# A change to a kernel

A Trainium2 kernel in Tile. Each change is traced through the code before it is run; then its result is given, and at the end why.

## The inputs

From the reference program:

~~~python
D_MODEL = 1024
BATCH = 1
SEQ = 2048
DEPTH = 1
D_MIX = D_MODEL
ATT_HEADS = 8
HEAD_DIM = 64
D_ATT = ATT_HEADS * HEAD_DIM
D_CONV = D_MIX - D_ATT
DILATED_PATTERNS = ((128, 1), (512, 4), (2048, 16))
ROPE_THETA = 500000.0
ROT_DIM = HEAD_DIM // 4
CONV_WIDTH = 31
N_MEM = 256
XATT_HEADS = 4
XATT_HEAD_DIM = D_MODEL // XATT_HEADS
D_FF = 4 * D_MODEL
D_IN = 3 * D_ATT + 2 * D_CONV
EPS = 1e-6
NEG_INF = -1e30
kernel_name = "hybrid_dilated_swa_conformer_encoder"
_drawn_inputs = setup_inputs
def setup_inputs(seed: int = 0) -> dict:
    key = jax.random.key(seed)
    ks = jax.random.split(key, 20)
    f32 = jnp.float32
    def w(k, shape, fan_in):
        return jax.random.normal(k, shape, f32) * (fan_in ** -0.5)
    def gain(k, shape):
        return 1.0 + 0.02 * jax.random.normal(k, shape, f32)
    return {
        "x": jax.random.normal(ks[0], (BATCH, SEQ, D_MODEL), f32),
        "mem": jax.random.normal(ks[1], (BATCH, N_MEM, D_MODEL), f32),
        "norm_mix_g": gain(ks[2], (DEPTH, D_MODEL)),
        "w_in": w(ks[3], (DEPTH, D_MODEL, D_IN), D_MODEL),
        "conv_w": w(ks[4], (DEPTH, CONV_WIDTH, D_CONV), CONV_WIDTH),
        "conv_b": 0.02 * jax.random.normal(ks[5], (DEPTH, D_CONV), f32),
        "conv_ln_g": gain(ks[6], (DEPTH, D_CONV)),
        "conv_ln_b": 0.02 * jax.random.normal(ks[7], (DEPTH, D_CONV), f32),
        "w_out": w(ks[8], (DEPTH, D_MIX, D_MODEL), D_MIX),
        "norm_x_g": gain(ks[9], (DEPTH, D_MODEL)),
        "norm_mem_g": gain(ks[10], (DEPTH, D_MODEL)),
        "w_xq": w(ks[11], (DEPTH, D_MODEL, D_MODEL), D_MODEL),
        "w_xk": w(ks[12], (DEPTH, D_MODEL, D_MODEL), D_MODEL),
        "w_xv": w(ks[13], (DEPTH, D_MODEL, D_MODEL), D_MODEL),
        "w_xo": w(ks[14], (DEPTH, D_MODEL, D_MODEL), D_MODEL),
        "norm_mlp_g": gain(ks[15], (DEPTH, D_MODEL)),
        "w_up": w(ks[16], (DEPTH, D_MODEL, D_FF), D_MODEL),
        "w_down": w(ks[17], (DEPTH, D_FF, D_MODEL), D_FF),
        "norm_final_g": gain(ks[18], (D_MODEL,)),
    }
def setup_inputs(seed=0):
    import zlib
    import numpy as np
    out = dict(_drawn_inputs(seed))
    spreads = {}
    factors = {'norm_mix_g': 5.658,
     'conv_b': 3.518,
     'conv_ln_g': 5.356,
     'conv_ln_b': 6.51,
     'norm_x_g': 8.0,
     'norm_mem_g': 8.0,
     'norm_mlp_g': 9.89,
     'norm_final_g': 8.463}
    for name, (base, spread) in spreads.items():
        noise = np.random.default_rng([zlib.crc32(name.encode()), seed]).standard_normal(out[name].shape)
        drawn = base * np.exp(spread * noise) if base else spread * noise
        out[name] = __import__('jax').numpy.asarray(drawn.astype(out[name].dtype))
    for name, factor in factors.items():
        out[name] = (out[name] * factor).astype(out[name].dtype)
    return out
~~~

## The kernel

This version passes the check below. Parts that the changes do not touch are left out, as marked.

~~~python
import math
from contextlib import ExitStack
from itertools import chain, islice
import numpy as np
import concourse.bass as bass
from concourse import mybir
from concourse.masks import make_identity
F32 = mybir.dt.float32
F32R = mybir.dt.float32r
F16 = mybir.dt.float16
BF16 = mybir.dt.bfloat16
I32 = mybir.dt.int32
AF = mybir.ActivationFunctionType
ALU = mybir.AluOpType
AX = mybir.AxisListType
PSUM = bass.MemoryType.PSUM
DRAM = bass.MemoryType.DRAM
P = 128
S = 2048
D = 1024
H = 8
HD = 64
DATT = 512
DCONV = 512
CW = 31
NMEM = 256
XH = 4
DFF = 4096
EPS = 1e-6
BIG = 1e30
KC = D // P
NG = S // 512
PADI = 16
ROW = 66
VW = 130
VR = 8 * VW
GV = {"mix": 0, "x": 8, "mlp": 16, "final": 24, "conv_b": 32, "ln_g": 36, "ln_b": 40}
def f(ap):
    return ap.bitcast(F32)
def hybrid_layer(ctx, tc, A, out):
    nc = tc.nc
    ACT, DVE, POOL, PE = nc.scalar, nc.vector, nc.gpsimd, nc.tensor
    def pool(name, space=None, stack=ctx, side="left"):
        kw = {"reuse_waits": "tile", "side": side} if space is None else {"space": space}
        return stack.enter_context(tc.tile_pool(name=name, bufs=1, **kw))
    def dma(o, i, q=None):
        (q or nc.sync).dma_start(o, i)
    dr = pool("dram", DRAM)
    top = pool("top", side="right")
    top.tile([P, 296], F32, name="tpad")
# ... lines 51 to 54 left out
    def ps(kind, name, shape=(P, 512), dtype=F32):
        if isinstance(banks[kind], str):
            kind = banks[kind]
        n = turn.get(kind, 0)
        turn[kind] = n + 1
        return psp.tile(list(shape), dtype, tag=f"bank{banks[kind][n % len(banks[kind])]}", name=name)
    last = {}
    def after(stack, *names):
        for nm in names:
            if nm in last:
                stack.enter_context(tc.issue_after(last[nm].ins))
    def pinned(gen, *names):
        while True:
            with ExitStack() as st:
                after(st, *names)
                if next(gen, st) is st:
                    return
            yield
    def weave(main, *sides):
        due = [0.0] * len(sides)
        for _ in main:
            for i, (side, rate) in enumerate(sides):
                due[i] += rate
                while due[i] >= 1:
                    due[i] -= 1
                    next(side, None)
    def drain(*gens):
        for g in gens:
            for _ in g:
                pass
    kscr = dr.tile([2, HD, H, 16, 160], F32R, name="kscr")
    qscr = dr.tile([2, HD, H, S], F32R, name="qscr")
    qfar = dr.tile([2, HD, H, 16, P], F32R, name="qfar")
    vtok = dr.tile([H // 2, 256 + S + 256, 2 * VW], F16, name="vtok")
    uscr = [dr.tile([P, 2080], F32, name=f"uscr{c}") for c in range(4)]
    xscr = [dr.tile([P, S], F32, name=f"xscr{k}") for k in range(KC)]
    cscr = [dr.tile([P, S], F32, name=f"cscr{c}") for c in range(4)]
    oscr = [dr.tile([S, 2 * ROW], F32, name=f"oscr{p}_1") for p in range(4)]
    ofar = [dr.tile([2, S, ROW], F32, name=f"oscr{p}_2") for p in range(4)]
    cath = [dr.tile([P, S], F32R, name=f"cath{k}") for k in range(KC)]
    catl = [dr.tile([P, S], F32R, name=f"catl{k}") for k in range(KC)]
    ascr = dr.tile([XH // 2, P, KC, 2 * NMEM], F32, name="ascr")
    bscr = dr.tile([KC, P, KC, P], F32, name="bscr")
    dscr = dr.tile([7, 4, P, 4, 256], F32, name="dscr")
    ident = cst.tile([P, P], F32, name="ident")
    make_identity(nc, ident)
    ones = cst.tile([P, 4], F32, name="ones")
    DVE.memset(ones, 1.0)
    zero = cst.tile([P, 64], F32, name="zero")
    DVE.memset(zero, 0.0)
    mhalf = cst.tile([P, 1], F32, name="mhalf")
    DVE.memset(mhalf, -0.5)
    gv = cst.tile([P, 64], F32, name="gv")
    gm = cst.tile([P, 8], F32, name="gm")
    vinv = cst.tile([P, 4], F32, name="vinv")
    vmul = cst.tile([P, 4], F32, name="vmul")
    cw = cst.tile([P, 4, 32], F32, name="cw")
    rmem = cst.tile([P, 4], F32, name="rmem")
    cst.tile([P, 56], F32, name="cpad")
    lin = ExitStack()
    def setup0():
        mvec = t2("mvec", F32, (8, P))
        dma(mvec, A["norm_mem_g"][0].rearrange("(k p) -> k p", p=P))
        pm = ps("c", "pmvec")
        PE.transpose(pm[:, 0:8], mvec, ident[0:8, 0:8])
        ACT.copy(gm, pm[:, 0:8])
    def setup():
# ... lines 122 to 124 left out
        for nm, key in (("norm_mix_g", "mix"), ("norm_x_g", "x"), ("norm_mlp_g", "mlp"),
                        ("conv_b", "conv_b"), ("conv_ln_g", "ln_g"), ("conv_ln_b", "ln_b")):
            v = A[nm][0].rearrange("(k p) -> k p", p=P)
            dma(vecs[GV[key]:GV[key] + v.shape[0], :], v)
        dma(vecs[GV["final"]:GV["final"] + 8, :], A["norm_final_g"].rearrange("(k p) -> k p", p=P))
        dma(cwn[0:CW, :], A["conv_w"][0])
        pv = ps("c", "pvec")
# ... lines 132 to 136 left out
    def gain(key, k):
        if key == "mem":
            return gm[:, k:k + 1]
        c = GV[key] + k
        return gv[:, c:c + 1]
    def rstd_col(dst, ss_ps, n, stat):
        v = stat.tile([P, 8], F32, tag="st_v", name="st_v", bufs=2)
        t = stat.tile([P, 8], F32, tag="st_t", name="st_t", bufs=2)
        DVE.tensor_scalar(v[:, :n], ss_ps, 1.0 / D, EPS, op0=ALU.mult, op1=ALU.add)
        newton_rsqrt(dst, v[:, :n], t[:, :n])
    def newton_rsqrt(dst, v, t):
        POOL.tensor_tensor(dst, v, mhalf.to_broadcast([P, v.shape[1]]), op=ALU.pow)
        DVE.tensor_tensor(t, dst, dst, op=ALU.mult)
        DVE.scalar_tensor_tensor(t, t, -0.5, v, op0=ALU.mult, op1=ALU.mult)
        DVE.scalar_tensor_tensor(dst, t, 1.5, dst, op0=ALU.add, op1=ALU.mult)
    def bcast_rows(dst_ps, col, n):
        for j in range(n):
            PE.transpose(dst_ps[:, j * P:(j + 1) * P], col[:, j:j + 1].to_broadcast([P, P]), ident)
    def wsplit2(wp, raw, name, bufs=2, shape=(P, 8, P), lo_eng=None):
        hi = wp.tile(list(shape), F32R, tag="whi", name=f"whi_{name}", bufs=bufs)
        lo = wp.tile(list(shape), F32R, tag="wlo", name=f"wlo_{name}", bufs=bufs)
        ACT.copy(hi, raw)
        (lo_eng or DVE).tensor_tensor(lo, raw, f(hi), op=ALU.subtract)
        return hi, lo
    def wcols(w, c0, n=P, rows=None):
        v = w.rearrange("(k p) m -> p k m", p=P)
        return v[:, :, c0:c0 + n] if rows is None else v[:, rows[0]:rows[1], c0:c0 + n]
    def mm3(o, lh, ll, rh, rl, first, end, more=False):
        PE.matmul(o, lh, rh, start=first, stop=False, skip_group_check=more)
        PE.matmul(o, lh, rl, start=False, stop=False, skip_group_check=more)
        last["pe"] = PE.matmul(o, ll, rh, start=False, stop=end, skip_group_check=more)
    w_in, w_out = A["w_in"][0], A["w_out"][0]
    w_xq, w_xk, w_xv, w_xo = (A[n][0] for n in ("w_xq", "w_xk", "w_xv", "w_xo"))
    w_up, w_down = A["w_up"][0], A["w_down"][0]
    def conv_load(c, n, alloc):
        u = alloc("u", (P, 542), f"cu{c}_{n}")
        dma(u, uscr[c][:, 512 * n:512 * n + 542])
        return u
    def conv_unit(c, n, alloc, u):
        acc = alloc("acc", (P, 512), f"cacc{c}_{n}")
        DVE.tensor_scalar(acc, u[:, 0:512], cw[:, c, 0:1], gain("conv_b", c), op0=ALU.mult, op1=ALU.add)
        for t in range(1, CW):
            DVE.scalar_tensor_tensor(acc, u[:, t:t + 512], cw[:, c, t:t + 1], acc, op0=ALU.mult, op1=ALU.add)
            if t % 4 == 0:
                yield
        dma(cscr[c][:, 512 * n:512 * (n + 1)], acc)
        yield
# ... lines 184 to 190 left out
        sm = alloc("sum", F32, f"lsum{n}")
        q = alloc("q", F32, f"lq{n}")
        col = [alloc(f"col{i}", F32, f"lcol{n}{i}", (P, 4)) for i in range(3)]
        def colsum(key):
            pc = ps("c", f"lps{n}{key}")
            for j in range(4):
                last["pe"] = PE.matmul(pc[:, j:j + 1], sm[:, j * P:(j + 1) * P], ones[:, 0:1], start=True, stop=True)
            return pc[:, 0:4]
        DVE.tensor_tensor(sm, cs[0], cs[1], op=ALU.add)
        DVE.tensor_tensor(sm, sm, cs[2], op=ALU.add)
        DVE.tensor_tensor(sm, sm, cs[3], op=ALU.add)
# ... lines 202 to 236 left out
    wp = pool("weights")
# ... lines 238 to 240 left out
    XH_ = {}
    XL_ = {}
    def xpool(part, i, n, name, shape=(P, 2, 512), dtype=F32R):
        return xna[n].tile(list(shape), dtype, tag=f"x{part}{i}", name=name)
    def xtiles(n):
        for i in range(KC // 2):
            for part, dst in (("h", XH_), ("l", XL_)):
                t = xpool(part, i, n, f"x{part}{i}_{n}")
                dst[2 * i, n], dst[2 * i + 1, n] = t[:, 0], t[:, 1]
    def load_nat(sp, src, name, bufs=10):
        t = [sp.tile([P, 512], F32, tag="nat", name=f"{name}_{e}", bufs=bufs) for e in range(2)]
        for e in range(2):
            dma(t[e], src[:, 512 * e:512 * e + 512])
        return t
    def nat_cols(t, k):
        return t[k // 4][:, (k % 4) * P:(k % 4 + 1) * P]
    def sumsq(sp, t, ss, j, n):
        for e in range(2):
            q = sp.tile([P, 512], BF16, tag="junk", name="junk", bufs=1)
            ACT.activation(q, t[e], AF.Square, accum_out=ss[:, n * e + j:n * e + j + 1])
    def rstd_nat(sp, nat, name):
        n = len(nat)
        ss = sp.tile([P, 8], F32, tag="ss", name=f"ss{name}", bufs=2)
        for j in range(n):
            sumsq(sp, nat[j], ss, j, n)
        r = sp.tile([P, 4], F32, tag="rs", name=f"rs{name}", bufs=2)
        DVE.tensor_tensor(ss[:, 0:n], ss[:, 0:n], ss[:, n:2 * n], op=ALU.add)
        rstd_col(r[:, 0:n], ss[:, 0:n], n, sp)
        return r
    def xprep(sp, n):
# ... lines 271 to 275 left out
        rbs = sp.tile([P, 512], F32, tag="rbs", name=f"rbs{n}", bufs=1)
        ACT.copy(rbs, rb)
        yield
        for k in range(KC):
# ... lines 280 to 282 left out
            xt = sp.tile([P, 512], F32, tag="xt", name=f"xts{n}_{k}", bufs=2)
            DVE.tensor_copy(xt, pt)
            dma(xscr[k][:, 512 * n:512 * (n + 1)], xt)
            xv = sp.tile([P, 512], F32, tag="xv", name=f"xv{n}_{k}", bufs=2)
# ... lines 287 to 290 left out
    def t2(name, dtype=F32, shape=(P, 512)):
        return lp.tile(list(shape), dtype, tag="t2", name=name, bufs=8)
    def memory(sp):
# ... lines 294 to 311 left out
        rbm = sp.tile([P, 2, NMEM], F32, tag="rbm", name="rbm")
# ... lines 313 to 316 left out
        def wtiles(name, shape=(P, 8, P)):
            i = cnt[0] % 4
            cnt[0] += 1
            if i < 2:
                return [wp.tile(list(shape), dt, tag=t, name=f"m{t}_{name}", bufs=2)
                        for t, dt in (("raw", F32), ("whi", F32R), ("wlo", F32R))]
            return [xpool(q, j, 2, f"m{q}{j}_{name}", shape, dt)
                    for q, j, dt in (("h", i - 2, F32), ("h", i, F32R), ("l", i, F32R))]
        def split(src, name, shape=(P, 8, P)):
            raw, hi, lo = wtiles(name, shape)
            dma(raw, src)
            ACT.copy(hi, raw)
            DVE.tensor_tensor(lo, raw, f(hi), op=ALU.subtract)
            return hi, lo
        def proj(w, name, th, tl):
            for j in range(KC):
                wh, wl = split(wcols(w, j * P), f"{name}{j}")
                pt = ps("mm", f"p{name}{j}")[:, 0:256]
                for k in range(KC):
                    mm3(pt, wh[:, k, :], wl[:, k, :], mh[k // 4][:, k % 4, :], ml[k // 4][:, k % 4, :],
                        k == 0, k == KC - 1)
                hv, lv = th[j // 4][:, j % 4, :], tl[j // 4][:, j % 4, :]
                ACT.copy(hv, pt)
                DVE.tensor_tensor(lv, pt, f(hv), op=ALU.subtract)
                yield
        def ttiles(name):
            return [[xpool(q, 2 + i, 3, f"t{q}{name}{i}", (P, 4, NMEM)) for i in range(2)] for q in "hl"]
# ... lines 344 to 395 left out
    def run(gens, steps):
        live = list(zip(gens, steps))
        while live:
            for g in list(live):
                for _ in range(g[1]):
                    if next(g[0], live) is live:
                        live.remove(g)
                        break
    def linear(wh, wl, n):
        pt = ps("mm", "lin")
        drain(linear_steps(pt, wh, wl, n))
        return pt
    def linear_steps(pt, wh, wl, n):
        for k in range(KC):
            mm3(pt, wh[:, k, :], wl[:, k, :], XH_[k, n], XL_[k, n], k == 0, k == KC - 1)
            if k < KC - 1:
                yield
    def pipeline(*units):
        next(units[0])
        next(units[0])
        if len(units) > 1:
            next(units[1])
        for i, u in enumerate(units):
            if i + 1 < len(units):
                next(units[i + 1])
            if i + 2 < len(units):
                next(units[i + 2])
            yield from u
    def glu(c, ns, fine=False):
        sig = {}
        def unit(x, c0):
            raw = wp.tile([P, 8, P], F32, tag="raw", name=f"raw_{x}{c}{ns[0]}", bufs=2)
# ... lines 428 to 445 left out
    def vscale():
        for pr in range(4):
# ... lines 448 to 457 left out
            with ExitStack() as st:
# ... lines 459 to 462 left out
                v = top.tile([P, 4], F32, tag="vs", name=f"vs{pr}", bufs=2)
# ... lines 464 to 470 left out
    def lin_v(g, ns):
        raws = []
        for e in range(2):
            raws.append(wp.tile([P, 8, P], F32, tag="raw", name=f"raw_v{g}{e}", bufs=2))
            dma(raws[e], wcols(w_in, 2 * DATT + 256 * g + P * e))
        yield
        wh = lbv.tile([P, 8, 256], F32R, tag="wvh", name=f"wvh{g}{ns[0]}")
        wl = lbv.tile([P, 8, 256], F32R, tag="wvl", name=f"wvl{g}{ns[0]}")
        for e, raw in enumerate(raws):
# ... lines 480 to 488 left out
        for t in range(4 * ns[0], 4 * ns[-1] + 4):
# ... lines 490 to 494 left out
            st = lbv.tile([P, 4, VW], F16, tag="vst", name=f"vst{g}_{t}", bufs=6)
# ... lines 496 to 503 left out
    def segs(c):
        o, p = [], 0
        while p < P:
            h, d = divmod(c * P + p, 48)
            m = min(48 - d, P - p)
            o.append((p, h, 16 + d, m))
            p += m
        return o
    def lin_qk(isq, c):
# ... lines 513 to 515 left out
        raw = wp.tile([P, 8, P], F32, tag="raw", name=f"raw_{nm}", bufs=2)
        if c == "r":
# ... lines 518 to 521 left out
            hi = wp.tile([P, 8, P], F32R, tag="whi", name=f"whi_{nm}", bufs=2)
            lo = wp.tile([P, 8, P], F32R, tag="wlo", name=f"wlo_{nm}", bufs=2)
# ... lines 524 to 534 left out
        def rope(n):
            t = []
            for i in range(2 if c == "r" else 0):
                t.append(t2(f"rope{i}_{nm}{n}"))
                dma(t[i], A["rope"][i, :, 512 * n:512 * (n + 1)])
            return t
        nxt = rope(0)
        yield
        def store(d, t, tail, q=None):
            if c != "r":
                for p, h, d0, m in segs(c):
                    dma(f(d[(slice(d0, d0 + m), h) + tail]), f(t[p:p + m]), q)
            else:
                v = d[(slice(0, 16), slice(0, H)) + tail]
                dma(f(v.rearrange("d h s -> (d h) s" if len(tail) == 1 else "d h r i -> (d h) r i")), f(t), q)
        w = 64 if isq else 80
        for n in range(NG):
            hf = n // 2
            i0 = 0 if isq or hf else PADI
            if n % 2 == 0:
                far = [lbk.tile([P, 16, 80], F32R, tag=f"st{x}", name=f"st{x}_{nm}{hf}", bufs=2)[:, :, 0:w] for x in "hl"]
# ... lines 556 to 575 left out
            if isq:
                o = t2(f"qh_{nm}{n}", F32R)
                l = lbk.tile([P, 512], F32R, tag="ql", name=f"ql_{nm}{n}", bufs=3)
# ... lines 579 to 593 left out
    def ln_tiles(pl):
        def alloc(role, dtype, name, shape=(P, 512)):
            if role[:3] == "col":
                return pl.tile(list(shape), F32, tag="cl_" + role, name=name)
            if role[:2] == "cs":
                return pl.tile(list(shape), F32, tag="u" if role[2] < "2" else "acc", name=name, bufs=2)
            return pl.tile(list(shape), dtype, tag="vr", name=name, bufs=2)
        return alloc
    def conv_units(pl, n, cs=(0, 1, 2, 3), ahead=True):
        def alloc(role, shape, name):
            return pl.tile(list(shape), F32, tag=role, name=name, bufs=2)
        u = conv_load(cs[0], n, alloc)
        yield
        yield
        for i, c in enumerate(cs):
            nxt = conv_load(cs[i + 1], n, alloc) if ahead and i + 1 < len(cs) else None
            yield from conv_unit(c, n, alloc, u)
            u = nxt or (conv_load(cs[i + 1], n, alloc) if i + 1 < len(cs) else None)
    def conv(pl, n):
        yield from pinned(conv_units(pl, n), "dve")
        yield from conv_ln(n, ln_tiles(pl))
    def both(*gens):
        for _ in zip(*gens):
            yield
        drain(*gens)
    def edges():
        zrow = wp.tile([64, 1, VR], F16, tag="raw", name="zrow", bufs=2)
        DVE.memset(zrow, 0.0)
        zb = zrow.to_broadcast([64, 4, VR])
        for t0 in (0, 256 + S):
            dma(vtok[:, t0:t0 + 256].rearrange("r (q x) e -> q r (x e)", q=64), zb)
        for c in range(4):
            dma(uscr[c][:, 0:15], zero[:, 0:15])
            dma(uscr[c][:, 15 + S:2080], zero[:, 0:17])
# ... lines 628 to 658 left out
        for _ in range(4):
            next(steps)
        weave(islice(steps, 8), (conv0, 1))
        for _ in range(4):
# ... lines 663 to 666 left out
    kq = pool("att_keys", side="right")
    aq = pool("att_q", side="right")
    mask = pool("mask", side="right").tile([P, 6 * 256 + P], F32, name="mask")
    dma(mask, A["masks"])
    wk = pool("att_work", side="right")
    wk.tile([P, 144], F32, name="wpad")
    def att_probs(pat, m, so, dst, mn):
        nk = dst.shape[1]
        last["dve"] = DVE.tensor_tensor_reduce(dst, so, mask[:, 256 * m:256 * m + nk], 1.0, 3e38, ALU.add, ALU.min, mn)
        last["act"] = ACT.activation(dst, dst, AF.Exp, bias=mn, scale=-1.0)
    def att_turn(sm):
        pt = ps("T", "pt", (P, 4, P))
        for j in range(4):
            last["pe"] = PE.transpose(pt[:, j, :], sm[:, j, :], ident)
        ph = wk.tile([P, 4, P], F16, tag="ph", name="ph", bufs=3)
        pl = wk.tile([P, 4, P], F16, tag="pl", name="pl", bufs=3)
        ACT.copy(ph, pt)
        DVE.tensor_tensor(pl, pt, ph, op=ALU.subtract)
        return ph, pl
    def att_pv(o, th_, tl_, vv, first, end):
        PE.matmul(o, th_, vv[:, 0:HD + 1], start=first, stop=False)
        PE.matmul(o[:, 0:HD], th_, vv[:, HD + 2:VW], start=False, stop=False)
        last["pe"] = PE.matmul(o, tl_, vv[:, 0:HD + 1], start=False, stop=end)
    def low_parts(pl, n, bufs, tag):
        t = [pl.tile([P, n], F32R, tag=f"{tag}{i}", name=f"{tag}{i}") for i in range(bufs)]
        for x in t:
            POOL.memset(f(x[64:P]), 0.0)
        return t
    def keys_of(h, p):
        k = kq.tile([P, 16, 64], F32R, tag="k", name=f"k{p}{h}", bufs=2)
        dma(f(k), f(kscr[:, :, h].rearrange("x d r i -> (x d) r i")[:, :, 32 * p:32 * p + 64]))
        return k
    def load_keys(h, p, slot=0):
        k = None
        if p:
            k = keys_of(h, p)
        qh = kq.tile([P, 512], F32R, tag="qh", name=f"qh{p}{h}", bufs=2)
        ql = qlow[slot]
        cols = slice(512 * p, 512 * p + 512)
        for x in range(2):
            dma(f(qh[64 * x:64 * x + 64]), f(qscr[0, :, h, cols]))
        dma(f(ql[0:64]), f(qscr[1, :, h, cols]))
        return k, (qh, ql)
    def turned(h, p, q):
        qh = kq.tile([P, 512], F32R, tag="qh", name=f"qt{p}{h}", bufs=2)
        for d, t in ((qh, q[0]), (qlow[1][0:64], q[1][0:64])):
            POOL.tensor_copy(d.rearrange("p (b i) -> p b i", b=4), t.rearrange("p (i b) -> p b i", b=4))
        return qh, qlow[1]
    def far_keys(p2_, h):
        k = p2_.tile([P, 16, 144], F32R, tag="k3", name=f"k3_{h}", bufs=2)
        dma(f(k), f(kscr[:, :, h].rearrange("x d r i -> (x d) r i")[:, :, 0:144]))
        return k
    def far_q(h, e):
        t = kq.tile([P, 1024], F32R, tag="k", name=f"qh3_{h}{e}", bufs=2)
        ql = qlow3[e]
        for x, d in ((0, t[0:64]), (0, t[64:P]), (1, ql[0:64])):
            dma(f(d), f(qfar[x, :, h, 8 * e:8 * e + 8, :].rearrange("d r i -> d (r i)")))
        return t, ql
    def att_far(p2_, h, k, vt, q, done):
        pr, hh = divmod(h, 2)
        o8 = {}
        def unit(rq, qh, ql):
            if rq % 2 == 0:
                o8[0] = p2_.tile([P, 8, ROW], F32, tag="o3", name=f"o3_{h}{rq}", bufs=2)
            o2 = o8[0]
            os_ = o2[:, 4 * (rq % 2):4 * (rq % 2) + 4]
            sm = wk.tile([P, 4, P], F32, tag="sm", name="sm", bufs=3)
# ... lines 734 to 766 left out
    def load_sum(p, pr):
        ld = aq.tile([P, 2, 4, 2, ROW], F32, tag="ld", name=f"ld{p}{pr}")
        ts = slice(512 * p, 512 * (p + 1))
        dma(ld[:, 0].rearrange("p j h e -> p j (h e)"), oscr[pr][ts].rearrange("(j p) e -> p j e", p=P))
        for hh in range(2):
            dma(ld[:, 1, :, hh], ofar[pr][hh, ts].rearrange("(j p) e -> p j e", p=P))
        return ld
    lds = {}
    def combine(p, pr, o0):
# ... lines 776 to 784 left out
        sm_ = top.tile([P, 5, 8], F32, tag="csm", name=f"csm{p}{pr}")
        e3 = top.tile([P, 3, 4, 2], F32, tag="ce", name=f"ce{p}{pr}")
        mm_ = sm_[:, 0].rearrange("p (j h) -> p j h", h=2)
        W = DVE if end else POOL
# ... lines 789 to 810 left out
        W.tensor_tensor(e3, e3, d2.unsqueeze(1).to_broadcast([P, 3, 4, 2]), op=ALU.mult)
        at = aq.tile([P, 4, 2, HD], F32, tag="cat", name=f"cat{p}{pr}")
# ... lines 813 to 820 left out
        ct = [cats[0][x, pr] if end else aq.tile([P, 512], F32R, tag=f"ct{x}", name=f"ct{x}{p}{pr}") for x in "hl"]
# ... lines 822 to 832 left out
    def att_units(p, far, then):
# ... lines 834 to 839 left out
        def load_v(pr, pats):
            q = POOL if p == 1 and pr == 0 else None
            if 2 in pats and far:
                vt[2] = far.tile([P, 16, 2 * VW], F16, tag="v3", name=f"v3_{pr}")
                dma(vt[2].rearrange("i r e -> i (r e)"), vtok[pr][256:256 + S].rearrange("(i r) e -> i (r e)", r=16))
            if 0 in pats:
                vt[0] = aq.tile([P, 5, 2 * VW], F16, tag="v1", name=f"v1_{p}{pr}")
# ... lines 847 to 849 left out
            if 1 in pats:
                vt[1] = aq.tile([P, 2, 4, 2 * VW], F16, tag="v2", name=f"v2_{p}{pr}")
# ... lines 852 to 854 left out
        def unit(pr, hh, pat, g, k, q_, opt, o0):
            if pat and not g and not hh:
                o1[0] = (far if far and pr % 2 == 0 else aq).tile([P, 4, 2, ROW], F32, tag="o1", name=f"o1_{p}{pr}")
            os_ = o1[0] if pat else o0
            sp_ = ps("S", "s")
            sm = wk.tile([P, 4, P], F32, tag="sm", name="sm", bufs=3)
# ... lines 861 to 907 left out
        for pr in range(H // 2):
            K = [load_keys(2 * pr + hh, p, hh) for hh in range(2)] if far else None
            o0 = aq.tile([P, 4, 2, ROW], F32, tag="o0", name=f"o0_{p}{pr}", bufs=2)
            tail = []
            for hh in range(2):
# ... lines 913 to 922 left out
                for pat in order:
                    if far and pr == H // 2 - 1 and pat == order[1]:
                        tail.append((hh, k, qs))
                        continue
                    opt = []
                    yield from [unit(pr, hh, pat, g, k, qs[pat], opt, o0) for g in range(2)]
                    if not far and pat == 0 and h < H - 1:
                        nxt = load_keys(h + 1, p)
            for hh, k, qs in tail:
                opt = []
                yield from [unit(pr, hh, order[1], g, k, qs[order[1]], opt, o0) for g in range(2)]
    def att(p, far=None):
        comb = iter(())
        def then(pr, o0):
            nonlocal comb
            drain(comb)
            comb = combine(p, pr, o0)
            next(comb)
# ... lines 941 to 952 left out
        for _ in comb:
            yield
    turn_w = [0]
    def wpost(src, name, shape=(P, 8, P)):
        raw = wp.tile(list(shape), F32, tag="raw", name=f"raw_{name}", bufs=2)
        dma(raw, src)
        n = turn_w[0]
        turn_w[0] += 1
        return wsplit2(wq if n % 4 > 1 else wp, raw, name, shape=shape)
    def wdown(p, fg, m):
        raw = wp.tile([P, 4, 256], F32, tag="raw", name=f"raw_d{p}{fg}_{m}", bufs=2)
        dma(raw, wcols(w_down, m * 256, 256, (4 * fg, 4 * fg + 4)))
        n = turn_w[0]
        turn_w[0] += 1
        w = wsplit2(wq if n % 4 > 1 else wp, raw, f"d{p}{fg}_{m}", shape=(P, 4, 256))
        if fg < 7 and fg % 3 == p:
            (b11, b12), (b21, b22) = ([raw[:, 2 * a:2 * a + 2, P * b:P * b + P] for b in range(2)] for a in range(2))
            for o, x, y in ((b11, b12, b11), (b12, b22, b12), (b22, b22, b11), (b21, b21, b22)):
                DVE.tensor_tensor(o, x, y, op=ALU.subtract)
            dma(dscr[fg, m], raw)
        return w
    wout = {}
    def ahead(m):
        raw = wp.tile([P, 8, P], F32, tag="raw", name=f"raw_o0{m}", bufs=2)
        dma(raw, wcols(w_out, m * P))
        yield
        wout[m] = wsplit2(wp, raw, f"o0{m}")
        turn_w[0] += 1
        yield
    banks.update(mm=(0, 1), S=(3, 4), T=(5, 6), O=(7, 2), c="T")
    qlow = low_parts(kq, 512, 2, "ql")
    with ExitStack() as st:
        p2_ = pool("att_far", stack=st, side="right")
        p2_.tile([P, 16, 144], F32R, tag="k3", name="k3", bufs=2)
        qlow3 = low_parts(p2_, 1024, 2, "ql3")
        p2_.tile([P, 176], F32, name="farpad")
        rest = pinned(pipeline(*(u for c in range(4) for u in glu(c, (2, 3), True)), ahead(0), ahead(1)), "pe")
        for _ in range(38):
            next(rest)
        c01 = []
        def ln_alloc(role, dtype, name, shape=(P, 512)):
            if role[:3] == "col":
                return top.tile(list(shape), F32, tag="cl_" + role, name=name)
            if role in ("cs0", "cs1"):
                if not c01:
                    c01.append(aq.tile([P, 2, 512], F32, tag="ld", name="lc01"))
                return c01[0][:, int(role[2])]
            if role in ("cs2", "cs3", "sum"):
                return aq.tile(list(shape), F32, tag={"cs2": "cth", "cs3": "ctl", "sum": "cat"}[role], name=name)
            return t2(name, dtype)
# ... lines 1003 to 1009 left out
    banks.update(mm=(0, 1, 2), O=(7,))
    wq = pool("w_post", side="right")
    xp_ = pool("post_x")
    zp = pool("post_z")
# ... lines 1014 to 1016 left out
    def tmp(name, bufs=4, dtype=F32, shape=(P, 512)):
        return pp.tile(list(shape), dtype, tag="tmp", name=name, bufs=bufs)
    def xquad(q, j, name):
        return xp_.tile([P, 4, 512], F32R, tag=f"x{q}{j}", name=name)
    def ytile(q, k, name, dtype=F32R):
        return yp.tile([P, 512], dtype, tag=f"y{q}{k}", name=name)
    def add_sq(hsl, ssum, first):
        if first:
            ACT.activation(ssum, hsl, AF.Square)
        else:
            q = tmp("sq")[:, 0:hsl.shape[1]]
            ACT.activation(q, hsl, AF.Square)
            DVE.tensor_tensor(ssum, ssum, q, op=ALU.add)
    def ssum_tile(name):
        return pp.tile([P, 512], F32, tag="ssum", name=f"ssum{name}", bufs=2)
    def rstd_from(ssum):
        pc = ps("c", "nps")
        n = ssum.shape[1] // P
        for j in range(n):
            PE.matmul(pc[:, j:j + 1], ssum[:, j * P:(j + 1) * P], ones[:, 0:1], start=True, stop=True)
        r = top.tile([P, 8], F32, tag="nr", name="nr", bufs=2)
        rstd_col(r[:, 0:n], pc[:, 0:n], n, top)
        return r
    def load_cat(p, half):
        d = cats.setdefault(p, {})
        for q in "hl":
            t = xquad(q, half, f"cat{q}{p}{half}")
            for e in range(4):
                d[q, 4 * (1 - half) + e] = t[:, e]
        for j in range(2):
            load_pair(p, half, j)
    def load_pair(p, half, j):
        for q, src in (("h", cath), ("l", catl)):
            for e in range(1 if p == 0 and half and j else 2):
                k = 4 * (1 - half) + 2 * j + e
                dma(f(cats[p][q, k]), f(src[k][:, 512 * p:512 * (p + 1)]))
    def resid_linear(load, rhs, korder, resid, hs, ssum, key, y, name, steps=False, wide=False):
        for ms in ((0, 1, 2, 3) if wide else (0, 1, 2), () if wide else (3,), (4,), (5,), (6,), (7,)):
            wt = [load(m) for m in ms]
# ... lines 1056 to 1073 left out
    def post(p):
# ... lines 1075 to 1078 left out
        hs = [zp.tile([P, 512], F32, tag=f"z{m}", name=f"h{p}_{m}") for m in range(KC)]
        def ytiles(name):
            return {(q, k): ytile(q, k, f"{name}{q}{p}_{k}") for k in range(KC) for q in "hl"}
        def from_x(m):
            x = tmp("res")
            dma(x, xscr[m][:, ts])
            return x
# ... lines 1086 to 1093 left out
        def soft(sp_, t):
            mx = top.tile([P, 2], F32, tag="xmx", name="xmx", bufs=3)
            dn = top.tile([P, 2], F32, tag="xdn", name="xdn", bufs=3)
# ... lines 1097 to 1107 left out
        def turn_probs(pth, ptl, t, pe):
            pb = ps("T", "ptx", (P, 4, P))
            for z in range(4):
                PE.transpose(pb[:, z, :], pe[:, P * z:P * z + P], ident)
            sl = slice(P * t, P * t + P)
            ACT.copy(pth[:, :, sl], pb)
            DVE.tensor_tensor(ptl[:, :, sl], pb, f(pth[:, :, sl]), op=ALU.subtract)
# ... lines 1115 to 1139 left out
        for _ in range(3):
# ... lines 1141 to 1149 left out
        FG = 8
# ... lines 1151 to 1153 left out
        for fg in range(FG):
            hh = {}
            for q in "hl":
                t = xquad(q, fg % 2, f"hh{q}{p}_{fg}")
                for j in range(4):
                    hh[q, j] = t[:, j]
            for c in range(4):
                wh, wl = wpost(wcols(w_up, fg * 512 + c * P), f"u{p}{fg}_{c}")
                pt = ps("mm", "up")
                for k in range(KC):
                    mm3(pt, wh[:, k, :], wl[:, k, :], y["h", k], y["l", k], k == 0, k == KC - 1)
                r = tmp("rl")
                last["dve"] = DVE.scalar_tensor_tensor(r, pt, 0.0, rsb, op0=ALU.max, op1=ALU.mult)
                ACT.activation(r, r, AF.Square)
                ACT.copy(hh["h", c], r)
                DVE.tensor_tensor(hh["l", c], r, f(hh["h", c]), op=ALU.subtract)
                yield
            if fg == FG - 1:
                fsum = ssum_tile(f"f{p}")
                load_cat(p + 1, 0)
            def down(mp2, wh, wl):
                for e in range(2):
                    m = 2 * mp2 + e
                    es = slice(P * e, P * e + P)
                    pt = ps("mm", "dn")
                    for k in range(4):
                        mm3(pt, wh[:, k, es], wl[:, k, es], hh["h", k], hh["l", k], k == 0, k == 3)
                    last["dve"] = DVE.tensor_tensor(hs[m], hs[m], pt, op=ALU.add)
                    if fg == FG - 1:
                        add_sq(hs[m], fsum, m == 0)
            for mp2 in range(4):
                down(mp2, *wdown(p, fg, mp2))
# ... lines 1186 to 1192 left out
        for j in range(4):
            c0 = P * j
            for g in range(2):
                ot = ytile("l", 2 * j + g, f"ot{p}{c0}{g}", F32)
                pt = ps("T", "ot")
                for i in range(4):
                    PE.transpose(pt[:, P * i:P * i + P], fin[4 * g + i][:, c0:c0 + P], ident)
                if g:
                    ACT.activation(ot, pt, AF.Copy, scale=r[:, j:j + 1])
                else:
                    DVE.tensor_scalar(ot, pt, r[:, j:j + 1], None, op0=ALU.mult)
                dma(out[0, 512 * p + c0:512 * p + c0 + P, 512 * g:512 * (g + 1)], ot)
            yield
    def last_mlp(hs, y, rsb):
        FG, p = 8, NG - 1
        banks.update(up=(4, 5, 6, 7), ux=(0, 1), uy=(2, 3), tr=(0, 1, 2, 3))
        acc = [xp_.tile([P, 4, 512], F32, tag=f"x{q}0", name=f"rows{q}") for q in "hl"]
        grow = aq.tile([P, D], F32, tag="ld", name="gain_row")
        dma(grow, A["norm_final_g"].unsqueeze(0).to_broadcast([P, D]))
        def row(t):
            return acc[t // 2][:, 2 * (t % 2):2 * (t % 2) + 2].rearrange("p a m -> p (a m)")
        def to_rows(g):
            t, c = divmod(g, 2)
            pt = ps("tr", f"hT{g}")
            for i in range(4):
                PE.transpose(pt[:, P * i:P * i + P], hs[4 * c + i][:, P * t:P * t + P], ident)
            ACT.copy(row(t)[:, 512 * c:512 * c + 512], pt)
        def split(t, src):
            ACT.copy(t[0], src)
            DVE.tensor_tensor(t[1], src, f(t[0]), op=ALU.subtract)
        def hidden(fg, c):
            wh, wl = wpost(wcols(w_up, fg * 512 + c * P), f"u{p}{fg}_{c}")
            pt = ps("up", "up")
            for k in range(KC):
                mm3(pt, wh[:, k, :], wl[:, k, :], y["h", k], y["l", k], k == 0, k == KC - 1)
                if fg == 0 and c < 2 and k % 2:
                    to_rows(4 * c + k // 2)
            r = tmp("rl") if c else cv.tile([P, 512], F32, tag="vr", name="rl", bufs=2)
            last["dve"] = DVE.scalar_tensor_tensor(r, pt, 0.0, rsb, op0=ALU.max, op1=ALU.mult)
            ACT.activation(r, r, AF.Square)
            return r
        def halves(x):
            return x.rearrange("p (j t) -> p j t", j=2)
        q1 = [xquad(q, 1, f"hq{q}") for q in "hl"]
        z1 = [[zp.tile([P, 512], F32R, tag=f"z{3 * i + n}", name=f"hz{i}{n}") for n in range(3)] for i in range(2)]
        A1, S3 = ([halves(x[:, n]) for x in q1] for n in range(2))
        A2 = [x[:, 2:4] for x in q1]
        S12, S4 = [x[0:2] for x in z1], [halves(x[2]) for x in z1]
        def parts(rs_, c):
            r, j = rs_[c], c % 2
            lo, hi = r[:, 0:256], r[:, 256:512]
            if c < 2:
                split([x[:, j] for x in A1], lo)
                DVE.tensor_tensor(lo, lo, hi, op=ALU.subtract)
                split([x[:, j] for x in S3], lo)
            else:
                r0 = rs_[j]
                split([x[:, j] for x in A2], r)
                DVE.tensor_tensor(r0[:, 256:512], r0[:, 256:512], hi, op=ALU.add)
                DVE.tensor_tensor(r0[:, 0:256], hi, r0[:, 0:256], op=ALU.subtract)
                split([x[j] for x in S12], r0)
                DVE.tensor_tensor(lo, lo, r0[:, 0:256], op=ALU.subtract)
                split([x[:, j] for x in S4], lo)
        def seven(fg):
            def direct(a, b):
                v = w_down.rearrange("(k p) (m h c) -> p k m h c", p=P, m=4, h=2)
                return [v[:, 4 * fg + 2 * a + j, :, b, :] for j in range(2)]
            def sums(a, b):
                v = dscr[fg].rearrange("m p k (h c) -> p k m h c", h=2)
                return [v[:, 2 * a + j, :, b, :] for j in range(2)]
            left, right = slice(0, 256), slice(256, 512)
            half = {"A11": A1, "S3": S3, "S4": S4, "A12": [x[:, :, left] for x in A2], "A22": [x[:, :, right] for x in A2]}
            at = {k: (lambda x, j, t, k=k: half[k][x][:, j, P * t:P * t + P]) for k in half}
            at["S2"] = lambda x, j, t: S12[x][j][:, P * t:P * t + P]
            at["S1"] = lambda x, j, t: S12[x][j][:, 256 + P * t:256 + P * t + P]
            X, Y, Z = ([ps(kind, "dn") for _ in range(2)] for kind in ("ux", "uy", "uy"))
            for n, (key, w, pts, more, t0, c0) in enumerate((
                    ("A11", direct(0, 0), X, False, 0, 0), ("A12", direct(1, 0), Y, False, 0, 0),
                    ("S2", sums(1, 1), X, True, 0, 1), ("S1", sums(0, 0), Z, False, 2, 1),
                    ("S3", sums(0, 1), X, True, 2, 1), ("S4", direct(1, 1), Z, True, 0, 1),
                    ("A22", sums(1, 0), X, True, 2, 0))):
                raw = wp.tile([P, 2, 512], F32, tag="raw", name=f"raw_d{p}{fg}{n}", bufs=2)
                for j in range(2):
                    dma(raw[:, j].rearrange("p (m c) -> p m c", m=4), w[j])
                i = turn_w[0]
                turn_w[0] += 1
                wh, wl = wsplit2(wq if i % 4 > 1 else wp, raw, f"d{p}{fg}_{n}", shape=(P, 2, 512))
                for t in range(2):
                    for j in range(2):
                        mm3(pts[t], at[key](0, j, t), at[key](1, j, t), wh[:, j], wl[:, j], not more and j == 0, j == 1,
                            more)
                    a = row(t0 + t).rearrange("p (m h c) -> p m h c", m=4, h=2)[:, :, c0, :]
                    last["dve"] = DVE.tensor_tensor(a, a, pts[t].rearrange("p (m c) -> p m c", m=4), op=ALU.add)
        rs_ = []
        for fg in range(FG - 1):
            for c in range(4):
                if c or not fg:
                    rs_.append(hidden(fg, c))
                parts(rs_, c)
            rs_ = [hidden(fg + 1, 0)]
            seven(fg)
        fg = FG - 1
        hh = [xquad(q, 1, f"hh{q}") for q in "hl"]
        for c in range(4):
            r = hidden(fg, c) if c else rs_[0]
            split([x[:, c] for x in hh], r)
        ws = [[wpost(wcols(w_down, 512 * c, 512, (4 * fg + 2 * z, 4 * fg + 2 * z + 2)), f"d{p}{fg}_{c}{z}", (P, 2, 512))
               for z in range(2)] for c in range(2)]
        ss = top.tile([P, 8], F32, tag="fin", name="fin")
        for t in range(4):
            for c in range(2):
                pt = ps("tr", "dn")
                for k in range(4):
                    wh, wl = ws[c][k // 2]
                    mm3(pt, *(x[:, k, P * t:P * t + P] for x in hh), wh[:, k % 2], wl[:, k % 2], k == 0, k == 3)
                a = row(t)[:, 512 * c:512 * c + 512]
                DVE.tensor_tensor(a, a, pt, op=ALU.add)
                ACT.activation(tmp("sq"), a, AF.Square, accum_out=ss[:, 2 * t + c:2 * t + c + 1])
            sq = top.tile([P, 1], F32, tag="fsq", name="fsq", bufs=2)
            DVE.tensor_tensor(sq, ss[:, 2 * t:2 * t + 1], ss[:, 2 * t + 1:2 * t + 2], op=ALU.add)
            r = top.tile([P, 8], F32, tag="nr", name="nr", bufs=2)
            rstd_col(r[:, 0:1], sq, 1, top)
            for c in range(2):
                a = row(t)[:, 512 * c:512 * c + 512]
                DVE.scalar_tensor_tensor(a, a, r[:, 0:1], grow[:, 512 * c:512 * c + 512], op0=ALU.mult, op1=ALU.mult)
                dma(out[0, 512 * p + P * t:512 * p + P * (t + 1), 512 * c:512 * c + 512], a, nc.scalar if c else None)
# ... lines 1319 to 1337 left out
    def m01(valid):
        return np.where(valid, np.float32(0), big).astype(np.float32)
# ... lines 1340 to 1356 left out
_INS = ['x', 'mem', 'norm_mix_g', 'w_in', 'conv_w', 'conv_b', 'conv_ln_g', 'conv_ln_b', 'w_out', 'norm_x_g',
        'norm_mem_g', 'w_xq', 'w_xk', 'w_xv', 'w_xo', 'norm_mlp_g', 'w_up', 'w_down', 'norm_final_g']
_OUTS = [((1, 2048, 1024), 'float32')]
def kernel(**inputs):
# ... lines 1361 to 1369 left out
    for name, a in src.items():
        a = _np.ascontiguousarray(a)
        arrays[f"in_{name}_dram"] = a
        args[name] = nc.dram_tensor(f"in_{name}_dram", a.shape, _mybir.dt.from_np(a.dtype), kind="ExternalInput").ap()
    outs = []
    for i, (shape, dtype) in enumerate(_OUTS):
        dt = _mybir.dt.from_np(_np.dtype(dtype))
        outs.append(nc.dram_tensor(f"out_{i}_dram", shape, dt, kind="ExternalOutput").ap())
# ... lines 1378 to 1383 left out
~~~

## The check

Each version is built for the chip and then run in the instruction-level simulator with its race detector on. The run must end, and the outputs must be finite and agree with the reference within bounds. A version can fail by a data race, a semaphore race, a deadlock, NaN or inf, wrong values, a read of memory that it has not written, or a refusal by the build. The simulator fills memory that was never written with NaN and refuses most reads of bytes that still belong to an earlier tile. Tile gives a tile its slot at its first write; tiles of one tag take their slots in the order in which the code first writes them, while other ready work may be reordered; a deadlock over slots is found when the kernel is built. The race detector takes semaphore waits and drains, with what follows from them, as order. Queue order serves between TensorE's matmuls and transposes, except in the row-tile case below; on another engine it does not order a compute instruction's write after an earlier compute instruction's read, whatever the distance. It also counts as data races, when nothing orders them, two engines on one PSUM bank and 32-partition quadrant, reads included; two matmuls from different row tiles of one tiling mode into one bank and quadrant; and two Pool instructions in which different Q7 cores both read or both write the same 16 partitions, the cores being counted from each operand's start partition. A wait on an engine's compute instruction covers its earlier compute instructions. Most reads of SBUF or PSUM bytes last written under another tensor's name are refused, padding included.

## Change 1, to the kernel above

~~~diff
--- before.py
+++ after.py
@@ -95,7 +95,6 @@
     catl = [dr.tile([P, S], F32R, name=f"catl{k}") for k in range(KC)]
     ascr = dr.tile([XH // 2, P, KC, 2 * NMEM], F32, name="ascr")
     bscr = dr.tile([KC, P, KC, P], F32, name="bscr")
-    dscr = dr.tile([7, 4, P, 4, 256], F32, name="dscr")
     ident = cst.tile([P, P], F32, name="ident")
     make_identity(nc, ident)
     ones = cst.tile([P, 4], F32, name="ones")
@@ -959,18 +958,6 @@
         n = turn_w[0]
         turn_w[0] += 1
         return wsplit2(wq if n % 4 > 1 else wp, raw, name, shape=shape)
-    def wdown(p, fg, m):
-        raw = wp.tile([P, 4, 256], F32, tag="raw", name=f"raw_d{p}{fg}_{m}", bufs=2)
-        dma(raw, wcols(w_down, m * 256, 256, (4 * fg, 4 * fg + 4)))
-        n = turn_w[0]
-        turn_w[0] += 1
-        w = wsplit2(wq if n % 4 > 1 else wp, raw, f"d{p}{fg}_{m}", shape=(P, 4, 256))
-        if fg < 7 and fg % 3 == p:
-            (b11, b12), (b21, b22) = ([raw[:, 2 * a:2 * a + 2, P * b:P * b + P] for b in range(2)] for a in range(2))
-            for o, x, y in ((b11, b12, b11), (b12, b22, b12), (b22, b22, b11), (b21, b21, b22)):
-                DVE.tensor_tensor(o, x, y, op=ALU.subtract)
-            dma(dscr[fg, m], raw)
-        return w
     wout = {}
     def ahead(m):
         raw = wp.tile([P, 8, P], F32, tag="raw", name=f"raw_o0{m}", bufs=2)
@@ -1182,7 +1169,7 @@
                     if fg == FG - 1:
                         add_sq(hs[m], fsum, m == 0)
             for mp2 in range(4):
-                down(mp2, *wdown(p, fg, mp2))
+                down(mp2, *wpost(wcols(w_down, mp2 * 256, 256, (4 * fg, 4 * fg + 4)), f"d{p}{fg}_{mp2}", (P, 4, 256)))
                 yield
         load_cat(p + 1, 1)
         r = rstd_from(fsum)
@@ -1253,30 +1240,42 @@
                 split([x[j] for x in S12], r0)
                 DVE.tensor_tensor(lo, lo, r0[:, 0:256], op=ALU.subtract)
                 split([x[:, j] for x in S4], lo)
-        def seven(fg):
-            def direct(a, b):
-                v = w_down.rearrange("(k p) (m h c) -> p k m h c", p=P, m=4, h=2)
-                return [v[:, 4 * fg + 2 * a + j, :, b, :] for j in range(2)]
-            def sums(a, b):
-                v = dscr[fg].rearrange("m p k (h c) -> p k m h c", h=2)
-                return [v[:, 2 * a + j, :, b, :] for j in range(2)]
+        def room(n, name):
+            if n < 2:
+                t = kq.tile([P, 1024], F32R, tag="k", name=name, bufs=2)
+            elif n == 2:
+                t = aq.tile([P, 1024], F32R, tag="ld", name=name)
+            elif n == 3:
+                t = aq.tile([P, 1024], F32R, tag="v2", name=name)
+            else:
+                return mask[:, 0:1024].rearrange("p (j m) -> p j m", j=2)
+            return f(t).rearrange("p (j m) -> p j m", j=2)
+        def quarter(fg, z, h):
+            t = room(2 * z + h, f"b{fg}{z}{h}")
+            v = w_down.rearrange("(k p) (m h c) -> p k m h c", p=P, m=4, h=2)
+            for j in range(2):
+                dma(t[:, j].rearrange("p (m c) -> p m c", m=4), v[:, 4 * fg + 2 * z + j, :, h, :])
+            return t
+        def seven(fg, b):
             left, right = slice(0, 256), slice(256, 512)
             half = {"A11": A1, "S3": S3, "S4": S4, "A12": [x[:, :, left] for x in A2], "A22": [x[:, :, right] for x in A2]}
             at = {k: (lambda x, j, t, k=k: half[k][x][:, j, P * t:P * t + P]) for k in half}
             at["S2"] = lambda x, j, t: S12[x][j][:, P * t:P * t + P]
             at["S1"] = lambda x, j, t: S12[x][j][:, 256 + P * t:256 + P * t + P]
             X, Y, Z = ([ps(kind, "dn") for _ in range(2)] for kind in ("ux", "uy", "uy"))
+            sums = {"S2": (b[4], b[1, 1], b[0, 0]), "S1": (b[0, 0], b[0, 1], b[0, 0]), "S3": (b[0, 1], b[1, 1], b[0, 1]),
+                    "A22": (b[1, 0], b[1, 0], b[4])}
             for n, (key, w, pts, more, t0, c0) in enumerate((
-                    ("A11", direct(0, 0), X, False, 0, 0), ("A12", direct(1, 0), Y, False, 0, 0),
-                    ("S2", sums(1, 1), X, True, 0, 1), ("S1", sums(0, 0), Z, False, 2, 1),
-                    ("S3", sums(0, 1), X, True, 2, 1), ("S4", direct(1, 1), Z, True, 0, 1),
-                    ("A22", sums(1, 0), X, True, 2, 0))):
-                raw = wp.tile([P, 2, 512], F32, tag="raw", name=f"raw_d{p}{fg}{n}", bufs=2)
-                for j in range(2):
-                    dma(raw[:, j].rearrange("p (m c) -> p m c", m=4), w[j])
+                    ("A11", b[0, 0], X, False, 0, 0), ("A12", b[1, 0], Y, False, 0, 0),
+                    ("S2", b[4], X, True, 0, 1), ("S1", b[0, 0], Z, False, 2, 1),
+                    ("S3", b[0, 1], X, True, 2, 1), ("S4", b[1, 1], Z, True, 0, 1),
+                    ("A22", b[1, 0], X, True, 2, 0))):
                 i = turn_w[0]
                 turn_w[0] += 1
-                wh, wl = wsplit2(wq if i % 4 > 1 else wp, raw, f"d{p}{fg}_{n}", shape=(P, 2, 512))
+                wh, wl = wsplit2(wq if i % 4 > 1 else wp, w, f"d{p}{fg}_{n}", shape=(P, 2, 512))
+                for k in {0: ("S1", "S2"), 1: ("S3", "A22")}.get(n, ()):
+                    o, x, y_ = sums[k]
+                    DVE.tensor_tensor(o, x, y_, op=ALU.subtract)
                 for t in range(2):
                     for j in range(2):
                         mm3(pts[t], at[key](0, j, t), at[key](1, j, t), wh[:, j], wl[:, j], not more and j == 0, j == 1,
@@ -1285,12 +1284,15 @@
                     last["dve"] = DVE.tensor_tensor(a, a, pts[t].rearrange("p (m c) -> p m c", m=4), op=ALU.add)
         rs_ = []
         for fg in range(FG - 1):
+            b = {4: room(4, "b")}
             for c in range(4):
                 if c or not fg:
                     rs_.append(hidden(fg, c))
+                for h in range(2) if 0 < c < 3 else ():
+                    b[c - 1, h] = quarter(fg, c - 1, h)
                 parts(rs_, c)
             rs_ = [hidden(fg + 1, 0)]
-            seven(fg)
+            seven(fg, b)
         fg = FG - 1
         hh = [xquad(q, 1, f"hh{q}") for q in "hl"]
         for c in range(4):
~~~

### Trace

1. Hunks in the diff's order.
- The DRAM tile `dscr` goes.
- `wdown` goes, with its `raw` tile, four in-place DVE subtractions and the store to `dscr`.
- `post` loads its down weights through `wpost(..., (P, 4, 256))`, tags `raw`, `whi`, `wlo`.
- `last_mlp` gains `room` and `quarter`. `room` takes SBUF tiles from `kq` tag `k` (bufs=2), `aq` tag `ld`, `aq` tag `v2`, and a view of `mask`. `quarter` loads a `w_down` quarter into one of them with two DMAs.
- `seven(fg, b)` loses its `raw` loads. It splits `b[...]` directly and forms the sums on DVE in place, after the splits of n=0 and n=1.
- The loop builds `b` for each `fg`, loading quarters at c=1 and c=2. PSUM kinds `ux`, `uy`, `tr` and `up` stay as they were.

2. `dscr`: does any reader remain? Its readers were `sums(a, b)` in `seven` and its writer was `wdown`. Both are gone, and the only call of `wdown` is replaced. No printed line names `dscr` now.

3. `post`'s down load: is the same thing computed? `wcols(w_down, mp2 * 256, 256, (4 * fg, 4 * fg + 4))` is the slice that `wdown` used. `wpost` allocates `raw` as [P, 4, 256], DMAs it, advances `turn_w` once and splits it. The result is (hi, lo), unpacked by `*` into `down(mp2, wh, wl)`. The removed subtractions wrote `raw` after its split, and only `dscr` used them. The slot of `raw` now frees sooner. Closed.

4. The algebra of the sums. Write b11=`b[0, 0]`, b12=`b[0, 1]`, b21=`b[1, 0]`, b22=`b[1, 1]`. The removed code made b11←b12−b11, b12←b22−b12, b22←b22−b11(new), b21←b21−b22(new). It paired them as S1 with (0,0), S3 with (0,1), S2 with (1,1), and A22 with (1,0).
- New n=0: `wsplit2` reads b11 raw for A11. Then S1 gives b11←b12−b11, and S2 gives `b[4]`←b22−b11(new), which is b22−b12+b11.
- New n=1: b21 raw is split for A12. Then S3 gives b12←b22−b12, and A22 gives b21←b21−`b[4]`.
- n=2 takes `b[4]`, n=3 the new b11, n=4 the new b12, n=5 b22 untouched, and n=6 the new b21.
Every pairing equals the old one. Each in-place subtraction has output and input on one identical pattern.

5. Layout of the quarters: for fg=0, z=1, h=0, j=1, `v[:, 4 * fg + 2 * z + j, :, h, :]` is v[:, 3, :, 0, :], shape [P, 4, 128]. The target `t[:, j].rearrange("p (m c) -> p m c", m=4)` is [P, 4, 128] as well. At the last trip, fg=6, the greatest k index is 24+2+1=27, inside 32. Closed.

6. The view of `mask`: `mask` is [P, 6*256+128] = [P, 1664] F32, so `mask[:, 0:1024]` fits, and rearranging it gives [P, 2, 512]. The bytes are first written by `dma(mask, A["masks"])`. `b[4]` is written by the S2 subtraction at n=0, under the name `mask` itself, and is read by the A22 subtraction at n=1 and the split at n=2. Writing after attention's reads is tracked as a dependency on the same tile. In the next fg the write follows the earlier split reads in the same way. Closed for the printed lines.

7. Tag `k`: two slots of 16*64*4 = 4096 bytes, as are 1024 F32R elements. fg=0 takes both for `b[0, 0]` and `b[0, 1]`. Their last readers are the splits at n=3 and n=4. fg=1 writes its pair after these in program order, so the slots come free. Nothing there holds a slot across iterations.

8. Tag `v2`: the attention tile is 2*4*260 F16 = 4160 bytes, against 4096 needed. There is one slot. `b[1, 1]` is last read by the split at n=5 of its own fg, and the next one comes after that. No other `v2` tile is printed in `last_mlp`.

9. Tag `ld`: how many slots are there, and who lives in them? `pool` opens every pool with `bufs=1`, and `load_sum`, `ln_alloc` and `room` name no `bufs` for `ld`, so there is one slot. Its size is 2*4*2*66*4 = 4224 bytes, so 4096 fits. But `last_mlp` opens with `grow = aq.tile([P, D], F32, tag="ld", name="gain_row")` and `dma(grow, A["norm_final_g"]...)`. No hunk touches those lines. `grow` thus gets the single slot at its first write, ahead of every quarter. Its readers are `DVE.scalar_tensor_tensor(a, a, r[:, 0:1], grow[:, 512 * c:512 * c + 512], ...)` in the closing loop over t, the last at t=3, c=1.

10. First trip with this slot. At fg=0, c=0 has no quarter. c=1 loads `b[0, 0]` and `b[0, 1]` from tag `k`. c=2 calls `quarter(0, 1, 0)`, and `room(2, ...)` makes tile b010 with tag `ld`. Its first write, the DMA for j=0, needs the slot, which `gain_row` holds until its reads at the end.

11. Can those reads run without b010? They read `a = row(t)[...]` after `DVE.tensor_tensor(a, a, pt, op=ALU.add)`, and that add follows `seven`'s adds into the same rows. In `seven(0, b)` the n=1 entry splits `b[1, 0]`, which is b010. Its products enter Y and are added into `row(0)` and `row(1)`. At n=6 the rewritten b010 also reaches `row(2)` and `row(3)`. So the release of `gain_row` waits for rows that need b010, and b010 waits for the release. That is a closed cycle.

12. Could reordering open it? Tiles of one tag are first written in code order, so b010 cannot come before `gain_row`, and even then the row sums would still need it first. The lines left out after `last_mlp` cannot shorten `gain_row`'s life. The cycle holds on every schedule.

13. Remaining place: `f(t)` on an F32R tile gives F32, which DMA, ACT and DVE all accept here. `wsplit2` still makes F32R operands for the matmuls. No fault.

14. Weighing: the arithmetic, shapes, `k`, `v2` and `mask` all hold. The single `ld` slot is held by `gain_row` over all seven groups while `b[1, 0]` asks for it at fg=0. This is certain, and slot assignment meets it at build time, before anything is simulated. The forecast is a deadlock over slots.

Verdict before the run: it deadlocks (chance of passing: 3 in 100).

### Result

The version deadlocked.

~~~text
DeadlockException: Deadlock detected!
Tile b111_24853 (needed by I-24854, InstDMACopy from kernel.py::47) is waiting for a slot of tag 'v2' of pool 'att_q' (bufs=1); all of that tag's slots are held by b011_24541.
Tile b010_24538 (needed by I-24539, InstDMACopy from kernel.py::47) is waiting for a slot of tag 'ld' of pool 'att_q' (bufs=1); all of that tag's slots are held by gain_row_24362.
Tile raw_u31_3_24865 (needed by I-24866, InstDMACopy from kernel.py::47) is waiting for a slot of tag 'raw' of pool 'weights' (bufs=2); all of that tag's slots are held by raw_u31_1_24771, raw_u31_2_24816.
Tile whi_u31_1_24773 (needed by I-24775, InstTensorCopy from kernel.py::157) is waiting for a slot of tag 'whi' of pool 'weights' (bufs=2); all of that tag's slots are held by whi_d30_3_24694, whi_d30_4_24712.
Tile b200_25117 (needed by I-25118, InstDMACopy from kernel.py::47) is waiting for a slot of tag 'k' of pool 'att_keys' (bufs=2); all of that tag's slots are held by b100_24805, b101_24808.
If the tiles on a line above must be live at the same time, raise bufs= for their tag or give some of them another tag.
  line 1380, in kernel: with _tile.TileContext(nc, schedule_with_timeline_sim=True) as tc, ExitStack() as ctx:
~~~

## Trying a fix

Steps 9 to 12 found it: `b010_24538` waits for tag `ld` of `att_q` (bufs=1), held by `gain_row_24362`; the four other waits queue behind it. The gain row is needed only in the closing loop, so it should take the slot after the last `seven`.

~~~diff
--- before.py
+++ after.py
@@ -1195,6 +1195,4 @@
         banks.update(up=(4, 5, 6, 7), ux=(0, 1), uy=(2, 3), tr=(0, 1, 2, 3))
         acc = [xp_.tile([P, 4, 512], F32, tag=f"x{q}0", name=f"rows{q}") for q in "hl"]
-        grow = aq.tile([P, D], F32, tag="ld", name="gain_row")
-        dma(grow, A["norm_final_g"].unsqueeze(0).to_broadcast([P, D]))
         def row(t):
             return acc[t // 2][:, 2 * (t % 2):2 * (t % 2) + 2].rearrange("p a m -> p (a m)")
@@ -1295,4 +1293,6 @@
             seven(fg, b)
         fg = FG - 1
+        grow = aq.tile([P, D], F32, tag="ld", name="gain_row")
+        dma(grow, A["norm_final_g"].unsqueeze(0).to_broadcast([P, D]))
         hh = [xquad(q, 1, f"hh{q}") for q in "hl"]
         for c in range(4):
~~~

The seven `b[1, 0]` quarters now pass through `ld` one after another, each done at the n=6 split, and `gain_row` follows the last. Its DMA waits only on earlier work, and its readers all come later. No space is added: 4096 bytes fit the 4224-byte slot. The in-place sums and the `mask` view run for the first time, so a hidden race or wrong value remains possible, though the algebra holds. Chance of passing: 87 in 100.

The patched version passed the check.

The pass confirms that the single `ld` slot was the fault and that no second one hid behind it in the check; the patched version was not run on a chip. The patch cures the deadlock and keeps all of the change. It gives up the early load of the gain row, which now waits for the last quarter's n=6 split. Two [P, 512] halves would fit the slots of tag `sm` of `wk` in size, but left-out lines may use the tag too.

## Why change 1 failed

A slot stays held until its tile's last use, and tiles of one tag get their slots in the order in which the code first writes them. When all slots of a tag are held, the use that would free one must therefore not depend on the tile that waits for it. Before the change the gain row kept `ld` safely, since nothing printed asked for the tag after it.

On a chip. The build stops while the instructions are being ordered, so no program exists and nothing reaches a chip.

The trace in hindsight. The forecast was right, and steps 9 to 11 decided it. Two side remarks do not hold. Step 1 says the change "forms the sums on DVE in place": three of the four are in place, while S2 writes `b[4]`, the view of `mask`, as step 4 itself has it. Step 12 suggests that the cycle would remain even with b010 ahead of `gain_row`, because "the row sums would still need it first". They would need it, but that need alone makes no cycle: the patched version gives all seven quarters the slot first, `gain_row` follows after the last split of `b[1, 0]`, and the build succeeds. With b010 alone ahead, a cycle would remain for another reason: the next quarter, b110, would wait for `gain_row` in the same way.

To carry over. When a change places new tiles under an existing tag, count the tag's slots, list the tiles that may still hold them, and check whether the last use that would free a slot depends on the new tile, through data or through other waits.
